# A change to a kernel

A Trainium2 kernel in raw Bass. Each change is traced through the code before it is run; then its result is given, and at the end why.

## The inputs

From the reference program:

~~~python
D_MODEL = 1024
BATCH = 1
SEQ = 512
DEPTH = 1
D_CONV = D_MODEL
CONV_K = 3
HEAD_DIM = 64
N_HEADS = D_MODEL // HEAD_DIM
N_KV_HEADS = 4
GROUP = N_HEADS // N_KV_HEADS
D_ATTN = N_HEADS * HEAD_DIM
D_KV = N_KV_HEADS * HEAD_DIM
WINDOW = 128
BLOCK = 128
ROPE_THETA = 10000.0
D_FF = 2816
N_MOD = 9
EPS = 1e-6
ADA_INIT = 0.5
NEG_INF = -1e30
IN_SPLITS = [D_CONV, D_CONV, D_CONV, D_ATTN, D_KV, D_KV, D_MODEL, D_MODEL]
IN_OFFSETS = [int(o) for o in np.cumsum(IN_SPLITS)[:-1]]
D_IN = int(sum(IN_SPLITS))
MIX_WIDTH = D_MODEL
NSA_WIDTH = MIX_WIDTH // 2
NSA_HEAD_DIM = 64
NSA_HEADS = NSA_WIDTH // NSA_HEAD_DIM
NSA_KV_HEADS = 2
NSA_GROUP = NSA_HEADS // NSA_KV_HEADS
NSA_KV_WIDTH = NSA_KV_HEADS * NSA_HEAD_DIM
CMP_STRIDE = 16
CMP_BLOCK = 2 * CMP_STRIDE
CMP_HIDDEN = 4 * NSA_HEAD_DIM
SEL_BLOCK = 64
N_SELECT = 16
WINDOW_2 = 512
Q_BLOCK = 128
FORCED_SCORE = 1.0e4
MLSTM_WIDTH = MIX_WIDTH - NSA_WIDTH
MLSTM_HEADS = 4
MLSTM_V_DIM = MLSTM_WIDTH // MLSTM_HEADS
def setup_inputs(seed=0):
    out = dict(first_inputs(seed))
    for name, value in second_inputs(seed + 1).items():
        if name != "x":
            out[name + "_2"] = value
    return out
def setup_inputs(seed=0):
    import zlib
    import numpy as np
    out = dict(_drawn_inputs(seed))
    spreads = {}
    factors = {'g_ffn1': 4.738,
     'sinks': 8.0,
     'g_ffn2': 4.909,
     'cmp_pos_k_2': 52.788,
     'cmp_pos_v_2': 7.582,
     'conv_b_2': 6.631,
     'mlstm_norm_2': 3.897,
     'mix_norm_post_2': 3.607,
     'xattn_norm_pre_2': 4.443,
     'mem_norm_2': 2.742,
     'xattn_norm_post_2': 13.285,
     'ffn_norm_pre_2': 11.202,
     'ffn_norm_post_2': 22.535}
    for name, (base, spread) in spreads.items():
        noise = np.random.default_rng([zlib.crc32(name.encode()), seed]).standard_normal(out[name].shape)
        drawn = base * np.exp(spread * noise) if base else spread * noise
        out[name] = __import__('jax').numpy.asarray(drawn.astype(out[name].dtype))
    for name, factor in factors.items():
        out[name] = (out[name] * factor).astype(out[name].dtype)
    return out
~~~

## The kernel

This version passes the check below. Parts that the changes do not touch are left out, as marked.

~~~python
from contextlib import ExitStack
import numpy as np
import concourse.bass as bass
from concourse import mybir
F32 = mybir.dt.float32
F32R = mybir.dt.float32r
ALU = mybir.AluOpType
ACT = mybir.ActivationFunctionType
AX = mybir.AxisListType.X
P = 128
S = 512
D = 1024
DT = D // P
NT = S // P
# ... lines 15 to 21 left out
BLOCK = P * DT * 2 * P
# ... lines 23 to 31 left out
STORED = (1, 0, 2, 3, 4, 6, 12, 13, 7, 14, 15, 5, 10, 11, 8, 9)
# ... lines 33 to 43 stand in the diff
def used(b):
# ... lines 45 to 55 left out
KAT, NCONST = {}, 0
# ... lines 57 to 59 left out
NDIST = S + P
class Joined:
    def __init__(self, first, second):
        self.first, self.second = first, second
# ... lines 64 to 66 left out
class Steps:
    def __init__(self, sem, names):
        self.sem, self.names, self.given = sem, names, 0
# ... lines 70 to 74 left out
    def at(self, name):
        return self.names.index(name) + 1
def build(nc, ten):
    ctx = ExitStack()
    with ctx:
        def sem(name):
            return ctx.enter_context(nc.semaphore(name))
        def alloc(stack, name, shape, dt=F32):
            return stack.enter_context(nc.sbuf_tensor(name, shape, dt))
# ... lines 84 to 86 left out
        mods = sb("mods", [P, 72])
        gains = sb("gains", [P, 5, DT])
        negsink = sb("negsink", [P, 16])
        c_act = sb("c_act", [P, DT])
        eps, warm = sb("eps", [P, 1]), sb("warm", [P, 1])
# ... lines 92 to 95 left out
        x = sb("x", [P, DT, S])
# ... lines 97 to 102 stand in the diff
        raw = [sb(f"raw{k}", [P, DT, 256]) for k in range(2)]
        w_hi = [sb(f"w_hi{k}", [P, DT, 256], F32R) for k in range(2)]
        w_lo = [sb(f"w_lo{k}", [P, DT, 256], F32R) for k in range(2)]
# ... lines 106 to 109 left out
        act32 = sb("act32", [P, 2, S])
        gained = [normed[0], normed[1], act32[:, 0, :], act32[:, 1, :]]
        normed2 = [buf.rearrange("p (a n) -> p a n", a=2) for buf in normed]
        square_pair = sb("square", [P, 2, S])
        square = [square_pair[:, k, :] for k in range(2)]
        sumsq = sb("sumsq", [P, S])
        consts = sb("consts", [P, NCONST])
        zeros = sb("zeros", [P, 256])
        ones = sb("ones", [P, P])
# ... lines 119 to 121 left out
        ps = ctx.enter_context(nc.psum_tensor("ps", [P, 8, S], F32))
# ... lines 123 to 129 left out
        with ExitStack() as s:
            selector = alloc(s, "selector", [97, NDIST])
# ... lines 132 to 145 stand in the diff
                ada_raw = [alloc(t, f"ada_raw{k}", [P, 2, D]) for k in range(2)]
                ada_acc = [alloc(t, f"ada_acc{k}", [P, D]) for k in range(2)]
# ... lines 148 to 209 left out
        with ExitStack() as s:
# ... lines 211 to 216 left out
            mem32 = [alloc(s, f"mem32_{k}", [P, MEM]) for k in range(2)]
# ... lines 218 to 225 stand in the diff
        def const(name, n=None):
            width = dict(CONSTS)[name] if n is None else n
            return consts[:, KAT[name]:KAT[name] + width]
# ... lines 229 to 235 stand in the diff
        block_done, block_used = sem("block_done"), sem("block_used")
        half_done, half_used = sem("half_done"), sem("half_used")
        ada_in = [sem("ada_in0"), sem("ada_in1")]
        ada_step, ada_sum = sem("ada_step"), sem("ada_sum")
# ... lines 240 to 243 left out
        sq_ready, sumsq_step = sem("sq_ready"), sem("sumsq_step")
        ms_ready, root_ready = sem("ms_ready"), sem("root_ready")
        rinv_ready, rstd_ready = sem("rinv_ready"), sem("rstd_ready")
        normed_ready, act32_ready, act_ready = sem("normed_ready"), sem("act32_ready"), sem("act_ready")
# ... lines 248 to 250 left out
        froot_ready, frinv_ready, fnorm_ready = sem("froot_ready"), sem("frinv_ready"), sem("fnorm_ready")
# ... lines 252 to 259 stand in the diff
        table_in = sem("table_in")
# ... lines 261 to 347 left out
        HALF = S // 2
# ... lines 349 to 374 left out
        def _(sp):
            def load(p, k, stored=None):
                at = 2 * p + k if stored is None else stored
                src = ten["weights"][bass.ds(at * BLOCK, BLOCK)]
                sp.dma_start(raw[k][:].rearrange("p t n -> p (t n)"),
                             src.rearrange("(p n) -> p n", p=P)).then_inc(raw_in[k], 16)
            def next_load(p, k, stored=None):
                sp.wait_ge(split_lo, 2 * p + k - 1)
                load(p, k, stored)
# ... lines 384 to 387 left out
            def next_ada(b, k):
# ... lines 389 to 415 stand in the diff
            next_ada(ADA_FIRST + 2, 0)
            sp.dma_start(consts[:, P:], ten["consts"][:, P:]).then_inc(consts_in, 16)
            for e, name in enumerate(("w2k", "w2v")):
                sp.dma_start(w2[:, e], ten[name].rearrange("(i p) n -> p i n", p=P)).then_inc(w2_in, 16)
# ... lines 420 to 442 left out
        def _(pe):
            norms, halves = [0], [0]
            def mm(out, lhsT, rhs, start=True, stop=True):
                return nc.tensor.matmul(out, lhsT, rhs, start=start, stop=stop)
# ... lines 447 to 496 left out
            def keep_warm(n, bank=6):
                for _ in range(n):
                    mm(ps[:, bank, 0:P], ones[:], zeros[:, 0:P])
            def add_columns(src, blocks=NT, stop=False):
                for i in range(blocks):
                    last = mm(ps[:, 4, i:i + 1], src[:, i * P:i * P + P], ones[:, 0:1], False,
                              stop and i == blocks - 1)
# ... lines 504 to 524 stand in the diff
                for i in range(blocks):
                    last = mm(ps[:, 5, i * P:i * P + P], rinv[:, i:i + 1].to_broadcast([P, P]), ident)
                last.then_inc(rstd_ready, 1)
                norms[0] += 1
            def stats(blocks=NT, begun=False):
# ... lines 530 to 532 left out
                spread(blocks)
# ... lines 534 to 540 stand in the diff
                    mm(ps[:, 4, NT + i:NT + i + 1], gsum[:, i * P:i * P + P], ones[:, 0:1], False, False)
# ... lines 542 to 548 stand in the diff
                last.then_inc(ms_ready, 1)
                pe.wait_ge(rinv_ready, nn + 1)
                for first, bank, ready in ((NT, 5, rstd_ready), (0, 7, final_ready)):
                    for i in range(NT):
                        last = mm(ps[:, bank, i * P:i * P + P],
                                  rinv[:, first + i:first + i + 1].to_broadcast([P, P]), ident)
                    last.then_inc(ready, 1)
# ... lines 556 to 562 stand in the diff
                    for i in range(NT):
                        at = e * NT + i
                        mm(ps[:, 4, at:at + 1], sums[:, i * P:i * P + P], ones[:, 0:1], False, False)
# ... lines 566 to 572 stand in the diff
                    for i in range(NT):
                        at = 2 * NT + i
                        last = mm(ps[:, 4, at:at + 1], xprod[e][:, i * P:i * P + P], ones[:, 0:1],
                                  False, e == 1 and i == NT - 1)
                last.then_inc(ms_ready, 1)
# ... lines 578 to 584 left out
            def two_blocks(b0, base, offset):
                for t in range(DT + 1):
                    for k, tile in ((0, t), (1, t - 1)):
                        if not 0 <= tile < DT:
                            continue
                        if tile == 0:
                            pe.wait_ge(split_lo, b0 + k + 1)
                            pe.wait_ge(block_used, b0 + k + 1 - offset)
                        pe.wait_ge(act_ready, base + tile + 1)
                        for u in range(2):
# ... lines 595 to 598 left out
                            last = mm(out, w_lo[k][:, tile, cut], act_hi[:, tile, :], False, tile == DT - 1)
# ... lines 600 to 625 stand in the diff
                    last = mm(ps[32 * c:32 * c + 32, 7, g * DT:g * DT + DT], quarter_sum[:],
                              ada_part[g % 2][:, c:32:4])
                last.then_inc(ada_sum, 1)
            def token_tail(b, tiles):
# ... lines 630 to 637 left out
                def sums(h, src, stop=False):
                    for i in range(2):
                        at = 2 * h + i
# ... lines 641 to 840 left out
                product(g1 - 1)
# ... lines 842 to 847 stand in the diff
                if pair >= 2:
                    pe.wait_ge(even_copied, pair - 1)
                    pe.wait_ge(odd_copied, pair - 1)
                k = 4 * (pair % 2)
                for first, end in ((0, S), (S, NDIST)):
                    for u in range(2):
                        rows = slice(64 * u, 64 * u + 33)
                        last = mm(ps[:, k + 2 * u + first // S, 0:end - first],
                                  relb[rows, 2 * pair + u, :], selector[rows, first:end])
# ... lines 857 to 868 stand in the diff
                last = mm(ps[:, 5, i * P:i * P + P], rinv[:, i:i + 1].to_broadcast([P, P]), ident)
            last.then_inc(rstd_ready, 1)
# ... lines 871 to 884 stand in the diff
                    out = ps[:, 2 * k + u, :]
                    mm(out, w_hi[k][:, t, cut], act_hi[:, t, :], t == 0, False)
                    mm(out, w_hi[k][:, t, cut], act_lo[:, t, :], False, False)
# ... lines 888 to 904 stand in the diff
            with pe.Fori(0, 6) as i:
# ... lines 906 to 1145 left out
        def _(act):
            norms = [0]
            count = {"normed": 0, "half": 0}
            def fn(out, in_, func=ACT.Copy, **kw):
                return nc.scalar.activation(out, in_, func, **kw)
            def wait(steps, name):
                act.wait_ge(steps.sem, steps.at(name))
            def hi(p, k):
                act.wait_ge(raw_in[k], 16 * (p + 1))
                act.wait_ge(block_done, 2 * p + k + 1)
                if isinstance(p, int) and 2 * p + k == AT["misc"]:
                    for half in range(2):
                        last = fn(gate_target(w_hi[k], half), gate_columns(raw[k], half))
                    last.then_inc(split_hi, 1)
                    return
                fn(w_hi[k][:], raw[k][:]).then_inc(split_hi, 1)
# ... lines 1162 to 1164 left out
            def squares(t, src, n=S):
                nn = norms[0]
                if t == 0:
                    if nn:
                        act.wait_ge(ms_ready, nn)
                    fn(sumsq[:, 0:n], src, ACT.Square).then_inc(sq_ready, 1)
                    norms[0] += 1
                    return
# ... lines 1173 to 1180 stand in the diff
                fn(root[:, 0:blocks], ps[:, 4, 0:blocks], ACT.Sqrt, bias=eps[:, 0:1],
                   scale=1.0 / D).then_inc(root_ready, 1)
            def prenorm(shift=None, first=0, end=DT, after=None):
                for t in range(first, end):
                    if after is not None and t:
                        after(t - 1)
                    act.wait_ge(normed_ready, count["normed"] + 1)
                    count["normed"] += 1
                    if shift is None:
                        fn(act_hi[:, t, :], gained[t % 4]).then_inc(act32_ready, 1)
                    else:
                        fn(act_hi[:, t, :], gained[t % 4], ACT.Identity,
                           bias=shift[:, t:t + 1]).then_inc(act32_ready, 1)
            def gained_squares(t, source, name="g_final", use=0):
                scale = col(name, t)
                if t == 0:
                    fn(gsum[:], source, ACT.Square, scale=scale).then_inc(gsq_ready, 1)
# ... lines 1198 to 1287 left out
            def attention(g0, g1, fill=None):
# ... lines 1289 to 1308 left out
                def hi_quarter(r):
                    m, quarter = divmod(r, 8)
                    if quarter < 4:
# ... lines 1312 to 1317 left out
                        if quarter == 3:
                            last.then_inc(split_hi, 1)
# ... lines 1320 to 1322 left out
                for g in range(g0, g1):
# ... lines 1324 to 1331 left out
                    if items[g] == ("sparse", 2, 3, 0):
# ... lines 1333 to 1340 stand in the diff
                act.wait_ge(brow_sum, pair + 1)
                k = 4 * (pair % 2)
# ... lines 1343 to 1376 stand in the diff
            prenorm(mods[:, 24:32])
# ... lines 1378 to 1567 left out
            for q in range(4):
                hi_next(AT["xq"] + q)
                pair = slice(2 * q, 2 * q + 2)
                fn(mn_hi[:, pair, :], kx[:, pair, :]).then_inc(qk_hi, 1)
# ... lines 1572 to 1579 left out
            fn(root[:, NT:], twosum[:, NT:], ACT.Sqrt, bias=eps[:, 0:1], scale=1.0 / D).then_inc(froot_ready, 1)
            prenorm()
# ... lines 1582 to 1587 stand in the diff
                    pool.wait_ge(sumsq_step, 5 * XPRE_NORM + t - 1)
                nc.gpsimd.tensor_tensor(sumsq[:], sumsq[:], square[t % 2][:], ALU.add).then_inc(sumsq_step, 1)
# ... lines 1590 to 1606 left out
            for t in range(4):
                pair = slice(2 * t, 2 * t + 2)
# ... lines 1609 to 1612 left out
        def _(dve):
# ... lines 1614 to 1618 left out
            def link(ins):
                ins.then_inc(v_step, 1)
                count["step"] += 1
                dve.wait_ge(v_step, count["step"])
            def lo(p, k):
                dve.wait_ge(split_hi, 2 * p + k + 1)
                if isinstance(p, int) and 2 * p + k == AT["misc"]:
# ... lines 1626 to 1628 left out
                    last.then_inc(split_lo, 1)
                    return
                v.tensor_tensor(w_lo[k][:], raw[k][:], w_hi[k][:].bitcast(F32),
                                ALU.subtract).then_inc(split_lo, 1)
# ... lines 1633 to 1637 left out
            def add_squares(t, n=S):
# ... lines 1639 to 1647 stand in the diff
                if t in (0, DT - 2, DT - 1):
# ... lines 1649 to 1653 left out
            def invert_root(blocks=NT):
                norms[0] += 1
                dve.wait_ge(root_ready, norms[0])
                v.reciprocal(rinv[:, 0:blocks], root[:, 0:blocks]).then_inc(rinv_ready, 1)
            def invert(blocks=NT):
                invert_root(blocks)
                dve.wait_ge(rstd_ready, norms[0])
# ... lines 1661 to 1670 left out
            def prenorm(gain, shift=None, begin=None):
                def low(t):
                    dve.wait_ge(act32_ready, count["act32"] - DT + t + 1)
                    high = act_hi[:, t, :].bitcast(F32)
                    if shift is None:
                        ins = v.tensor_tensor(act_lo[:, t, :], gained[t % 4], high, ALU.subtract)
                    else:
                        ins = v.scalar_tensor_tensor(out=act_lo[:, t, :], in0=gained[t % 4],
                                                     scalar=shift[:, t:t + 1], in1=high,
                                                     op0=ALU.add, op1=ALU.subtract)
                    ins.then_inc(act_ready, 1)
                count["act32"] += DT
                for t in range(DT):
                    if begin is not None and t == 1:
                        begin()
                        low(0)
                    if t >= 2 and (begin is None or t > 2):
                        low(t - 2)
                    v.scalar_tensor_tensor(out=gained[t % 4], in0=x[:, t, :], scalar=gain[:, t:t + 1],
                                           in1=ps[:, 5, :], op0=ALU.mult,
                                           op1=ALU.mult).then_inc(normed_ready, 1)
                low(DT - 2)
                low(DT - 1)
# ... lines 1694 to 1748 left out
            def ada_fold(g):
                dve.wait_ge(ada_step, DT * (g + 1))
                turned_sums = act32[:].rearrange("p a n -> p (a n)")
# ... lines 1752 to 1763 stand in the diff
                dve.wait_ge(ada_zero, g - 1)
            def ada_block(g, i, k):
                slot = ada_raw[k]
                dve.wait_ge(ada_in[k], 16 * (2 * g + i - 3))
                for u in range(2):
                    t = 4 * i + 2 * k + u
                    at = slice(t, t + 1) if isinstance(t, int) else bass.ds(t, 1)
                    dve.wait_ge(ada_step, DT * g + t)
# ... lines 1772 to 1807 stand in the diff
            def gain(i, scale, name):
# ... lines 1809 to 1811 left out
            def token_tail(b0, tiles):
                def add_y(i, m, h, sums, n=2):
                    dve.wait_ge(tail_done, i)
                    at = y[:, m:m + n, token_half(h)]
                    v.tensor_tensor(at, at, sums.rearrange("p (a n) -> p a n", a=n),
                                    ALU.add).then_inc(tail_used, 1)
                def sum_half(h):
                    at = sumsq[:, token_half(h)]
                    dve.wait_ge(tail_square, 3 if h else 1)
                    for u in range(2):
                        ins = v.tensor_tensor(at, at, tail_squares(2 * h)[:, u * HALF:u * HALF + HALF], ALU.add)
# ... lines 1823 to 1838 left out
                def add_half(h, m, at, n=2):
                    buf = gained[m // 2][:, (m % 2) * HALF:(m % 2 + n) * HALF]
                    out = x[:, m:m + n, token_half(h)]
                    dve.wait_ge(v_step, at)
# ... lines 1843 to 1849 left out
                dve.wait_ge(split_hi, b0 + 4)
                v.tensor_tensor(w_lo[1][:, 0:tiles, :], raw[1][:, 0:tiles, :],
# ... lines 1852 to 1858 stand in the diff
                invert_half(0)
# ... lines 1860 to 2036 left out
            v.memset(eps[:], EPS).then_inc(filled, 1)
            dve.wait_ge(filled, 1)
            dve.wait_ge(rel_in, 32)
# ... lines 2040 to 2048 left out
            for pair in range(4):
                dve.wait_ge(brow_sum, pair + 1)
                k = 4 * (pair % 2) + 2
# ... lines 2052 to 2057 stand in the diff
            v.tensor_tensor(quarter_sum[:], ada_part[0][:], ada_part[1][:],
# ... lines 2059 to 2087 stand in the diff
            modulation(3, 9)
# ... lines 2089 to 2426 left out
            def memory_block(q, between=None):
# ... lines 2428 to 2435 left out
                else:
                    v.tensor_copy(vx[:, :, 256 * (q - 4):256 * (q - 4) + 256],
                                  ps[:, 2 * (b % 2), :].rearrange("p (i n) -> p i n", n=256)) \
# ... lines 2439 to 2445 stand in the diff
                memory_block(q)
# ... lines 2447 to 2450 left out
            dve.wait_ge(rstd_ready, norms[0])
# ... lines 2452 to 2455 left out
            for q in range(4):
                b = AT["xq"] + q
                lo_next(b)
                pair = slice(2 * q, 2 * q + 2)
# ... lines 2460 to 2545 left out
def tiles(w):
    rows, n = w.shape
    out = np.zeros((P, DT, n), w.dtype)
    out[:, :rows // P] = w.reshape(rows // P, P, n).transpose(1, 0, 2)
    return out
def weight_blocks(a):
    blocks = []
    def add(*parts):
        blocks.append(np.concatenate([tiles(w) for w in parts], axis=2))
# ... lines 2555 to 2558 left out
        first = 0
# ... lines 2560 to 2604 left out
    ffn(a["w_gate_up_2"][0], a["w_down_2"][0])
# ... lines 2606 to 2614 stand in the diff
        part = np.asarray(vec).reshape(-1, P).T
# ... lines 2616 to 2657 left out
    half = buckets // 2
# ... lines 2659 to 2682 left out
    ten = {name: nc.dram_tensor(f"in_{name}", value.shape, F32, kind="ExternalInput").ap()
           for name, value in arrays.items()}
# ... lines 2685 to 2689 left out
~~~

## The check

Each version is built for the chip and then run in the instruction-level simulator with its race detector on. The run must end, and the outputs must be finite and agree with the reference within bounds. A version can fail by a data race, a semaphore race, a deadlock, NaN or inf, wrong values, a read of memory that it has not written, or a refusal by the build. The simulator fills memory that was never written with NaN and refuses most reads of bytes that still belong to an earlier tile.

## Change 1, to the kernel above

~~~diff
--- before.py
+++ after.py
@@ -33,11 +33,11 @@
 CMP = (AT["cmpk"], AT["cmpk"] + 1, AT["cmpv"], AT["cmpv"] + 1)
 ADA_BLOCKS = 9 * DT // 2
 ADA_FIRST = 8
-ADA_PIECES = tuple((1 - i % 2, i // 2) for i in range(ADA_FIRST))
+ADA_PIECES = ((1, 0), (0, 0), (1, 1), (0, 1))
 ROW_BANKS = (6, 4)
 WARM = 3
 START = 2
-XPRE_NORM = 6
+XPRE_NORM = 5
 SCORE_BANKS = (0, 1, 4, 5)
 def done(b):
     return b + START + 1
@@ -97,6 +97,9 @@
         with ExitStack() as s:
             tail_gain, tail_sq = alloc(s, "tail_gain", [P, DT, S]), alloc(s, "tail_sq", [P, 4, S])
         with ExitStack() as s:
+            alloc(s, "open_hole", [P, DT, S])
+            open_sq = alloc(s, "open_sq", [P, DT, S])
+        with ExitStack() as s:
             diag_tiles = alloc(s, "diag", [P, 4, S])
             diag = [diag_tiles[:, h, :] for h in range(4)]
         act_hi, act_lo = sb("act_hi", [P, DT, S], F32R), sb("act_lo", [P, DT, S], F32R)
@@ -132,14 +135,14 @@
             rel = alloc(s, "rel", [97, 8])
             relb = alloc(s, "relb", [97, 8, P])
             biasrow = [alloc(s, f"biasrow{h}", [P, NDIST]) for h in range(8)]
-            ada_rows = [alloc(s, f"ada_rows{k}", [P, 256]) for k in range(2)]
+            ada_rows = [alloc(s, f"ada_rows{k}", [P, S]) for k in range(2)]
         with ExitStack() as s:
             hid_hi, hid_lo = alloc(s, "hid_hi", [P, 8, S], F32R), alloc(s, "hid_lo", [P, 8, S], F32R)
             with ExitStack() as t:
-                ada_slots = [alloc(t, f"ada_slot{b}", [P, DT, 256]) for b in range(2)]
+                ada_slots = [alloc(t, "ada_slot0", [P, DT, S])]
             y = alloc(s, "y", [P, DT, S])
             with ExitStack() as t:
-                ada_slots += [alloc(t, f"ada_slot{b}", [P, DT, 256]) for b in range(2, 6)]
+                ada_slots += [alloc(t, f"ada_slot{b}", [P, DT, S]) for b in (1, 2)]
             with ExitStack() as t:
                 silu = [alloc(t, f"silu{k}", [P, S]) for k in range(2)]
                 prod = [alloc(t, f"prod{k}", [P, S]) for k in range(2)]
@@ -218,8 +221,8 @@
             with ExitStack() as t:
                 sc3 = [*(alloc(t, f"sc3_{k}", [P, 2, 256]) for k in range(2)), normed2[0]]
                 pt3 = [alloc(t, "pt3", [P, 2, 256]), normed2[1]]
-        ada_slots += ada_slots[0:2]
-        assert len(ada_slots) == ADA_FIRST
+        ada_slots.append(ada_slots[0])
+        assert len(ada_slots) == len(ADA_PIECES)
         scratch = nc.dram_tensor("bias_rows", (8, P, NDIST), F32, kind="Internal").ap()
         def col(name, i=0, n=1):
             return cols[:, CAT[name] + i:CAT[name] + i + n]
@@ -229,7 +232,7 @@
         ident = const("ident")
         x_in, cols_in, consts_in, w2_in = sem("x_in"), sem("cols_in"), sem("consts_in"), sem("w2_in")
         ident_in = sem("ident_in")
-        ada_first_in = [sem(f"ada_first_in{b}") for b in range(ADA_FIRST)]
+        ada_first_in = [sem(f"ada_first_in{b}") for b in range(len(ADA_PIECES))]
         sel_in, rel_in, mem_in = sem("sel_in"), sem("rel_in"), sem("mem_in")
         raw_in = [sem("raw_in0"), sem("raw_in1")]
         split_hi, split_lo = sem("split_hi"), sem("split_lo")
@@ -252,8 +255,9 @@
         scaled_ready = sem("scaled_ready")
         x_ready, mem_hi, mem_ready = sem("x_ready"), sem("mem_hi"), sem("mem_ready")
         silu_ready, hid_ready = sem("silu_ready"), sem("hid_ready")
-        first_hi, second_half = sem("first_hi"), sem("second_half")
-        rows_copied, columns_done, pair_mods = sem("rows_copied"), sem("columns_done"), sem("pair_mods")
+        early_hi, early_lo = sem("early_hi"), sem("early_lo")
+        open_act, open_dve, open_pool = sem("open_act"), sem("open_dve"), sem("open_pool")
+        rows_copied, columns_done, quad_mods = sem("rows_copied"), sem("columns_done"), sem("quad_mods")
         relb_ready, brow_sum = sem("relb_ready"), sem("brow_sum")
         even_copied, odd_copied = sem("even_copied"), sem("odd_copied")
         brow_out = sem("brow_out")
@@ -389,27 +393,26 @@
                 sp.wait_ge(ada_step, 2 * b - 2)
                 load_ada(b, k)
             def load_first(b):
-                if b >= 6:
-                    sp.wait_ge(ada_step, 2 * (b - 6) + 2)
-                sp.dma_start(ada_slots[b][:].rearrange("p t n -> p (t n)"),
-                             ten["ada"][b * BLOCK:(b + 1) * BLOCK].rearrange("(p n) -> p n", p=P)) \
-                    .then_inc(ada_first_in[b], 16)
-            for u in range(2):
-                sp.dma_start(rel[64 * u:64 * u + 32, :], ten["rel"]).then_inc(rel_in, 16)
-            sp.dma_start(selector[64:97, :], ten["selector"]).then_inc(sel_in, 16)
-            sp.dma_start(ident, ten["consts"][:, 0:P]).then_inc(ident_in, 16)
+                if b == 3:
+                    sp.wait_ge(ada_step, 4)
+                g, j = ADA_PIECES[b]
+                group = ten["ada"][4 * g * BLOCK:(4 * g + 4) * BLOCK]
+                group = group.rearrange("(b p u n) -> p b u n", b=4, p=P, u=2)
+                for u in range(2):
+                    sp.dma_start(ada_slots[b][:, u:DT:2, :],
+                                 group[:, :, u, S * j:S * j + S]).then_inc(ada_first_in[b], 16)
             sp.dma_start(x[:], ten["x"]).then_inc(x_in, 16)
-            load(0, 0)
             load_first(0)
             load_first(1)
+            load(0, 0)
             load(0, 1)
-            for b in range(2, ADA_FIRST):
-                load_first(b)
-            next_load(1, 0)
+            load_first(2)
+            load_first(3)
             sp.wait_ge(even_copied, 4)
             sp.wait_ge(odd_copied, 4)
             for h in range(8):
                 sp.dma_start(scratch[h], biasrow[h][:]).then_inc(brow_out, 16)
+            next_load(1, 0)
             next_load(1, 1)
             next_ada(ADA_FIRST, 0)
             next_ada(ADA_FIRST + 1, 1)
@@ -504,21 +507,21 @@
                 return last
             def begin_stats(blocks=NT):
                 mm(ps[:, 4, 0:blocks], zeros[:, 0:P], ones[:, 0:blocks], True, False)
-                pe.wait_ge(sumsq_step, 5 * (norms[0] + 1))
+                pe.wait_ge(sumsq_step, 5 * norms[0])
                 add_columns(sumsq, blocks)
             def begin_stats_alone():
                 nn = norms[0]
                 mm(ps[:, 4, 0:NT], zeros[:, 0:P], ones[:, 0:NT], True, False)
                 for t in range(6):
-                    pe.wait_ge(sq_ready, DT * nn + t + 1)
+                    pe.wait_ge(sq_ready, DT * (nn - 1) + t + 1)
                     last = add_columns(square[t % 2] if t else sumsq)
                     if t:
                         last.then_inc(sumsq_step, 1)
             def end_sums(blocks=NT):
                 nn = norms[0]
-                pe.wait_ge(sq_ready, DT * nn + DT - 1)
+                pe.wait_ge(sq_ready, DT * (nn - 1) + DT - 1)
                 add_columns(square[0], blocks)
-                pe.wait_ge(sq_ready, DT * nn + DT)
+                pe.wait_ge(sq_ready, DT * (nn - 1) + DT)
                 add_columns(square[1], blocks, stop=True).then_inc(ms_ready, 1)
             def spread(blocks=NT):
                 pe.wait_ge(rinv_ready, norms[0] + 1)
@@ -534,7 +537,7 @@
                 keep_warm(WARM)
             def begin_two_stats():
                 mm(ps[:, 4, 0:2 * NT], zeros[:, 0:P], ones[:, 0:2 * NT], True, False)
-                pe.wait_ge(sumsq_step, 5 * (norms[0] + 1))
+                pe.wait_ge(sumsq_step, 5 * norms[0])
                 add_columns(sumsq)
                 pe.wait_ge(gsum_step, 5)
                 for i in range(NT):
@@ -542,7 +545,7 @@
             def two_stats():
                 nn = norms[0]
                 for e in range(2):
-                    pe.wait_ge(sq_ready, DT * nn + DT - 1 + e)
+                    pe.wait_ge(sq_ready, DT * (nn - 1) + DT - 1 + e)
                     for i in range(NT):
                         last = mm(ps[:, 4, i:2 * NT:NT], square[e][:, i * P:i * P + P], gfinal2[:, e, :],
                                   False, e == 1 and i == NT - 1)
@@ -556,7 +559,7 @@
                 norms[0] += 1
             def begin_three_stats():
                 mm(ps[:, 4, 0:3 * NT], zeros[:, 0:P], ones[:, 0:3 * NT], True, False)
-                pe.wait_ge(sumsq_step, 5 * (norms[0] + 1))
+                pe.wait_ge(sumsq_step, 5 * norms[0])
                 pe.wait_ge(gsum_step, 10)
                 pe.wait_ge(xsum_ready, 1)
                 for e, sums in enumerate((sumsq, gsum, xsum)):
@@ -566,7 +569,7 @@
             def three_stats():
                 nn = norms[0]
                 for e in range(2):
-                    pe.wait_ge(sq_ready, DT * nn + DT - 1 + e)
+                    pe.wait_ge(sq_ready, DT * (nn - 1) + DT - 1 + e)
                     for i in range(NT):
                         mm(ps[:, 4, i:2 * NT:NT], square[e][:, i * P:i * P + P], xgain2[:, e, :], False, False)
                     pe.wait_ge(xprod_ready, e + 1)
@@ -600,26 +603,25 @@
                         if tile == DT - 1:
                             last.then_inc(block_done, 1)
             def ada_piece_rows(i):
-                pe.wait_ge(ada_first_in[i], 16)
+                pe.wait_ge(ada_first_in[i], 32)
                 if i >= 2:
                     pe.wait_ge(rows_copied, i - 1)
                 for r in range(2):
                     for c in range(4):
                         t = 4 * r + c
-                        last = mm(ps[32 * c:32 * c + 32, ROW_BANKS[i % 2], 0:256],
+                        last = mm(ps[32 * c:32 * c + 32, ROW_BANKS[i % 2], :],
                                   c_act[:, t:t + 1].to_broadcast([P, 32]), ada_slots[i][:, t, :],
                                   r == 0, r == 1)
-                    last.then_inc(ada_step, 1)
+                        if c % 2:
+                            last.then_inc(ada_step, 1)
             def ada_piece_columns(i):
                 pe.wait_ge(rows_copied, i + 1)
                 if i >= 2:
-                    pe.wait_ge(pair_mods, i // 2)
-                for u in range(2):
-                    at = ADA_PIECES[i][0] * DT + 2 * ADA_PIECES[i][1] + u
+                    pe.wait_ge(quad_mods, 1)
+                for u in range(4):
+                    at = ADA_PIECES[i][0] * DT + 4 * ADA_PIECES[i][1] + u
                     last = mm(ps[:, 7, at:at + 1], ada_rows[i % 2][:, u * P:u * P + P], quarter_sum[:, 0:1])
                 last.then_inc(columns_done, 1)
-                if i >= ADA_FIRST - 2:
-                    mm(ps[:, ROW_BANKS[i % 2], 0:P], ones[:], zeros[:, 0:P]).then_inc(ada_sum, 1)
             def ada_folded_columns(g):
                 pe.wait_ge(ada_folded, g - 1)
                 for c in range(4):
@@ -842,6 +844,8 @@
             for k in range(START):
                 pe.wait_ge(filled, 1)
                 mm(ps[:, 6, k:k + 1], ones[:], ones[:, 0:1]).then_inc(block_done, 1)
+            for _ in range(WARM + 2):
+                mm(ps[:, 7, 0:256], ones[:], zeros[:])
             pe.wait_ge(sel_in, 32)
             pe.wait_ge(relb_ready, 1)
             for pair in range(4):
@@ -857,12 +861,17 @@
                 last.then_inc(brow_sum, 1)
             pe.wait_ge(even_copied, 4)
             pe.wait_ge(odd_copied, 4)
-            begin_stats()
-            pe.wait_ge(sq_ready, DT)
-            add_columns(square[0])
-            add_columns(square[1], stop=True).then_inc(ms_ready, 1)
+            mm(ps[:, 4, 0:NT], zeros[:, 0:P], ones[:, 0:NT], True, False)
+            for t in (2, 3, 4):
+                pe.wait_ge(open_act, t + 1)
+                add_columns(open_sq[:, t, :])
+            pe.wait_ge(open_pool, 1)
+            add_columns(open_sq[:, 0, :])
+            pe.wait_ge(open_dve, 1)
+            add_columns(open_sq[:, 5, :], stop=True).then_inc(ms_ready, 1)
             pe.wait_ge(c_ready, 1)
             ada_piece_rows(0)
+            keep_warm(2, bank=3)
             pe.wait_ge(ident_in, 16)
             pe.wait_ge(rinv_ready, 1)
             for i in range(NT):
@@ -871,14 +880,17 @@
             norms[0] += 1
             pe.wait_ge(quarter_ready, 1)
             ada_piece_columns(0)
+            keep_warm(4, bank=3)
             ada_piece_rows(1)
             keep_warm(2, bank=3)
             ada_piece_columns(1)
-            keep_warm(2 * WARM, bank=3)
+            keep_warm(3 * WARM, bank=3)
             def early_tile(k, t):
                 if t == 0:
+                    pe.wait_ge(early_lo, k + 1)
+                    pe.wait_ge(block_used, k + 1)
+                if t == 4:
                     pe.wait_ge(split_lo, k + 1)
-                    pe.wait_ge(block_used, k + 1)
                 pe.wait_ge(act_ready, t + 1)
                 for u in range(2):
                     cut = slice(u * P, u * P + P)
@@ -888,17 +900,19 @@
                     last = mm(out, w_lo[k][:, t, cut], act_hi[:, t, :], False, t == DT - 1)
                 if t == DT - 1:
                     last.then_inc(block_done, 1)
-            for j in range(4):
-                early_tile(0, 2 * j)
-                if j < 3:
-                    ada_piece_rows(2 * j + 2)
-                    ada_piece_rows(2 * j + 3)
-                early_tile(0, 2 * j + 1)
-                if j < 3:
-                    ada_piece_columns(2 * j + 2)
-                    ada_piece_columns(2 * j + 3)
-                early_tile(1, 2 * j)
-                early_tile(1, 2 * j + 1)
+            for t in range(4):
+                early_tile(0, t)
+            ada_piece_rows(2)
+            early_tile(1, 0)
+            early_tile(1, 1)
+            ada_piece_rows(3)
+            ada_piece_columns(2)
+            early_tile(1, 2)
+            ada_piece_columns(3)
+            early_tile(1, 3)
+            for k in range(2):
+                for t in range(4, DT):
+                    early_tile(k, t)
             ffn(0, AT["ffn1"], 0)
             act = [(act_hi, act_lo)] * 2
             stats(begun=True)
@@ -1173,8 +1187,8 @@
                 nn -= 1
                 if t == DT - 2:
                     fn(warm[:], eps[:, 0:1], ACT.Sqrt)
-                if t >= 3 or nn:
-                    act.wait_ge(sumsq_step, 5 * nn + max(0, t - 2))
+                if t >= 3 or nn > 1:
+                    act.wait_ge(sumsq_step, 5 * (nn - 1) + max(0, t - 2))
                 fn(square[t % 2][:, 0:n], src, ACT.Square).then_inc(sq_ready, 1)
             def take_root(blocks=NT):
                 act.wait_ge(ms_ready, norms[0])
@@ -1333,8 +1347,12 @@
                         act.wait_ge(block_used, used(AT["mo"] + 1))
                         fn(mo[:], mo[:], ACT.Sigmoid).then_inc(ca.sem, ca.one("mo"))
                 outs(g1 - 1)
+            for u in range(2):
+                act.dma_start(rel[64 * u:64 * u + 32, :], ten["rel"]).then_inc(rel_in, 16)
+            act.dma_start(selector[0:33, :], ten["selector"]).then_inc(sel_in, 16)
+            act.dma_start(selector[64:97, :], ten["selector"]).then_inc(sel_in, 16)
             act.dma_start(cols[:], ten["cols"]).then_inc(cols_in, 16)
-            act.dma_start(selector[0:33, :], ten["selector"]).then_inc(sel_in, 16)
+            act.dma_start(ident, ten["consts"][:, 0:P]).then_inc(ident_in, 16)
             act.wait_ge(cols_in, 16)
             fn(c_act[:], col("c", 0, DT), ACT.Silu).then_inc(c_ready, 1)
             for pair in range(4):
@@ -1343,34 +1361,34 @@
                 fn(biasrow[2 * pair][:], ps[:, k:k + 2, :].rearrange("p a n -> p (a n)")[:, 0:NDIST]) \
                     .then_inc(even_copied, 1)
             act.wait_ge(x_in, 16)
-            for t in range(DT):
-                squares(t, x[:, t, :])
+            for t in range(5):
+                fn(open_sq[:, t, :], x[:, t, :], ACT.Square).then_inc(open_act, 1)
+            fn(warm[:], eps[:, 0:1], ACT.Sqrt)
+            norms[0] += 1
             take_root()
-            act.wait_ge(raw_in[0], 16)
-            for u in range(2):
-                half = slice(4 * u, 4 * u + 4)
-                fn(w_hi[0][:, half, :], raw[0][:, half, :]).then_inc(split_hi if u else first_hi, 1)
             def rows_out(i):
-                act.wait_ge(ada_step, 2 * i + 2)
+                act.wait_ge(ada_step, 4 * i + 4)
                 if i >= 2:
                     act.wait_ge(columns_done, i - 1)
-                fn(ada_rows[i % 2][:], ps[:, ROW_BANKS[i % 2], 0:256]).then_inc(rows_copied, 1)
-            def second_hi(u):
+                fn(ada_rows[i % 2][:], ps[:, ROW_BANKS[i % 2], :]).then_inc(rows_copied, 1)
+            def half_hi(k, u):
                 if u == 0:
-                    act.wait_ge(raw_in[1], 16)
+                    act.wait_ge(raw_in[k], 16)
                 half = slice(4 * u, 4 * u + 4)
-                fn(w_hi[1][:, half, :], raw[1][:, half, :]).then_inc(split_hi if u else second_half, 1)
+                fn(w_hi[k][:, half, :], raw[k][:, half, :]).then_inc(split_hi if u else early_hi, 1)
             rows_out(0)
             rows_out(1)
-            second_hi(0)
-            for j in range(4):
-                act.wait_ge(pair_mods, j + 1)
-                prenorm(mods[:, 0:8], first=2 * j, end=2 * j + 2)
-                if j == 0:
-                    second_hi(1)
-                if j < 3:
-                    rows_out(2 * j + 2)
-                    rows_out(2 * j + 3)
+            half_hi(0, 0)
+            act.wait_ge(quad_mods, 1)
+            prenorm(mods[:, 0:8], first=0, end=2)
+            half_hi(1, 0)
+            prenorm(mods[:, 0:8], first=2, end=4)
+            half_hi(0, 1)
+            half_hi(1, 1)
+            rows_out(2)
+            rows_out(3)
+            act.wait_ge(quad_mods, 2)
+            prenorm(mods[:, 0:8], first=4, end=DT)
             ffn(AT["ffn1"], x, second_split=True)
             take_root()
             act.wait_ge(mods_ready, 2)
@@ -1582,6 +1600,9 @@
             ffn(AT["ffn3"], y, second_split=True, tail=True)
         @block.gpsimd
         def _(pool):
+            pool.wait_ge(open_act, 2)
+            nc.gpsimd.tensor_tensor(open_sq[:, 0, :], open_sq[:, 0, :], open_sq[:, 1, :],
+                                    ALU.add).then_inc(open_pool, 1)
             def sum_square(t):
                 pool.wait_ge(sq_ready, DT * XPRE_NORM + t + 1)
                 if t > 1:
@@ -1639,9 +1660,9 @@
                 nn = norms[0]
                 if t in (0, DT - 2, DT - 1):
                     return
-                dve.wait_ge(sq_ready, DT * nn + t + 1)
+                dve.wait_ge(sq_ready, DT * (nn - 1) + t + 1)
                 if t > 1:
-                    dve.wait_ge(sumsq_step, 5 * nn + t - 1)
+                    dve.wait_ge(sumsq_step, 5 * (nn - 1) + t - 1)
                 v.tensor_tensor(sumsq[:, 0:n], sumsq[:, 0:n], square[t % 2][:, 0:n],
                                 ALU.add).then_inc(sumsq_step, 1)
             def add_gained(t, use=0):
@@ -1752,12 +1773,12 @@
                 v.transpose(turned_sums, ada_acc[g % 2][:]).then_inc(ada_turned, 1)
                 dve.wait_ge(ada_turned, g - 1)
                 if g >= 4:
-                    dve.wait_ge(ada_sum, g - 1)
+                    dve.wait_ge(ada_sum, g - 3)
                 v.tensor_reduce(ada_part[g % 2][:], turned_sums.rearrange("p (b i) -> p b i", i=32),
                                 AX, ALU.add).then_inc(ada_folded, 1)
             def ada_start(g):
                 if g < 4:
-                    dve.wait_ge(ada_sum, g - 1)
+                    dve.wait_ge(ada_step, 2 * DT)
                 else:
                     dve.wait_ge(ada_folded, g - 3)
                 v.memset(ada_acc[g % 2][:], 0.0).then_inc(ada_zero, 1)
@@ -1772,36 +1793,37 @@
                     v.scalar_tensor_tensor(out=ada_acc[g % 2][:], in0=slot[:, u, :],
                                            scalar=c_act[:, at], in1=ada_acc[g % 2][:],
                                            op0=ALU.mult, op1=ALU.add).then_inc(ada_step, 1)
-            def first_low(u):
-                dve.wait_ge(split_hi if u else first_hi, 1)
+            def half_low(k, u):
+                if u:
+                    dve.wait_ge(split_hi, k + 1)
+                else:
+                    dve.wait_ge(early_hi, k + 1)
                 half = slice(4 * u, 4 * u + 4)
-                ins = v.tensor_tensor(w_lo[0][:, half, :], raw[0][:, half, :],
-                                      w_hi[0][:, half, :].bitcast(F32), ALU.subtract)
-                if u == 1:
-                    ins.then_inc(split_lo, 1)
-            def second_low(u):
-                if u:
-                    dve.wait_ge(split_hi, 2)
-                else:
-                    dve.wait_ge(second_half, 1)
-                half = slice(4 * u, 4 * u + 4)
-                ins = v.tensor_tensor(w_lo[1][:, half, :], raw[1][:, half, :],
-                                      w_hi[1][:, half, :].bitcast(F32), ALU.subtract)
-                if u == 1:
-                    ins.then_inc(split_lo, 1)
-            def pair_modulation(j):
+                v.tensor_tensor(w_lo[k][:, half, :], raw[k][:, half, :], w_hi[k][:, half, :].bitcast(F32),
+                                ALU.subtract).then_inc(split_lo if u else early_lo, 1)
+            def quad_modulation(j):
                 dve.wait_ge(columns_done, 2 * j + 2)
-                pair = slice(2 * j, 2 * j + 2)
-                link(v.tensor_tensor(mods[:, 0:16].rearrange("p (g n) -> p g n", g=2)[:, :, pair],
-                                     ps[:, 7, 0:16].rearrange("p (g n) -> p g n", g=2)[:, :, pair],
-                                     col("b_ada", 0, 16).rearrange("p (g n) -> p g n", g=2)[:, :, pair],
+                quad = slice(4 * j, 4 * j + 4)
+                link(v.tensor_tensor(mods[:, 0:16].rearrange("p (g n) -> p g n", g=2)[:, :, quad],
+                                     ps[:, 7, 0:16].rearrange("p (g n) -> p g n", g=2)[:, :, quad],
+                                     col("b_ada", 0, 16).rearrange("p (g n) -> p g n", g=2)[:, :, quad],
                                      ALU.add))
-                v.scalar_tensor_tensor(out=gains[:, 0, pair], in0=mods[:, 8 + 2 * j:10 + 2 * j], scalar=1.0,
-                                       in1=col("g_ffn1", 2 * j, 2), op0=ALU.add,
-                                       op1=ALU.mult).then_inc(pair_mods, 1)
-                dve.wait_ge(pair_mods, j + 1)
+                v.scalar_tensor_tensor(out=gains[:, 0, quad], in0=mods[:, 8 + 4 * j:12 + 4 * j], scalar=1.0,
+                                       in1=col("g_ffn1", 4 * j, 4), op0=ALU.add,
+                                       op1=ALU.mult).then_inc(quad_mods, 1)
+                dve.wait_ge(quad_mods, j + 1)
+            def early_normed(t):
+                v.scalar_tensor_tensor(out=gained[t % 4], in0=x[:, t, :], scalar=gains[:, 0, t:t + 1],
+                                       in1=ps[:, 5, :], op0=ALU.mult,
+                                       op1=ALU.mult).then_inc(normed_ready, 1)
+            def early_low(t):
+                count["act32"] += 1
+                dve.wait_ge(act32_ready, count["act32"])
+                v.scalar_tensor_tensor(out=act_lo[:, t, :], in0=gained[t % 4],
+                                       scalar=mods[:, t:t + 1], in1=act_hi[:, t, :].bitcast(F32),
+                                       op0=ALU.add, op1=ALU.subtract).then_inc(act_ready, 1)
             def modulation(first, end):
-                dve.wait_ge(ada_sum, end)
+                dve.wait_ge(ada_sum, end - 2)
                 cut = slice(8 * first, 8 * end)
                 link(v.tensor_tensor(mods[:, cut], ps[:, 7, cut], col("b_ada", 8 * first, 8 * (end - first)),
                                      ALU.add))
@@ -1852,7 +1874,7 @@
                                 w_hi[1][:, 0:tiles, :].bitcast(F32), ALU.subtract).then_inc(split_lo, 1)
                 add_squares(2)
                 add_squares(3)
-                dve.wait_ge(sumsq_step, 5 * norms[0] + 3)
+                dve.wait_ge(sumsq_step, 5 * (norms[0] - 1) + 3)
                 add_y(1, 4, 0, ps[:, 0, :])
                 sum_half(0)
                 add_y(2, 6, 0, ps[:, 2, :])
@@ -2052,6 +2074,13 @@
                 v.tensor_copy(biasrow[2 * pair + 1][:],
                               ps[:, k:k + 2, :].rearrange("p a n -> p (a n)")[:, 0:NDIST]) \
                     .then_inc(odd_copied, 1)
+            dve.wait_ge(x_in, 16)
+            for t in (5, 6, 7):
+                last = v.tensor_tensor(open_sq[:, t, :], x[:, t, :], x[:, t, :], ALU.mult)
+            link(last)
+            link(v.tensor_tensor(open_sq[:, 5, :], open_sq[:, 5, :], open_sq[:, 6, :], ALU.add))
+            v.tensor_tensor(open_sq[:, 5, :], open_sq[:, 5, :], open_sq[:, 7, :],
+                            ALU.add).then_inc(open_dve, 1)
             dve.wait_ge(ident_in, 16)
             link(v.tensor_tensor(ada_part[0][:], ident[:, 0:32], ident[:, 32:64], ALU.add))
             link(v.tensor_tensor(ada_part[1][:], ident[:, 64:96], ident[:, 96:P], ALU.add))
@@ -2059,29 +2088,26 @@
                             ALU.add).then_inc(quarter_ready, 1)
             dve.wait_ge(cols_in, 16)
             v.tensor_scalar(negsink[:], col("sinks", 0, 16), -1.0, None, ALU.mult).then_inc(mods_ready, 1)
-            for t in range(DT):
-                add_squares(t)
             norms[0] += 1
             dve.wait_ge(root_ready, 1)
             v.reciprocal(rinv[:, 0:NT], root[:, 0:NT]).then_inc(rinv_ready, 1)
-            first_low(0)
-            first_low(1)
             dve.wait_ge(rstd_ready, 1)
-            for j in range(4):
-                pair_modulation(j)
-                for t in (2 * j, 2 * j + 1):
-                    v.scalar_tensor_tensor(out=gained[t % 4], in0=x[:, t, :], scalar=gains[:, 0, t:t + 1],
-                                           in1=ps[:, 5, :], op0=ALU.mult,
-                                           op1=ALU.mult).then_inc(normed_ready, 1)
-                for t in (2 * j, 2 * j + 1):
-                    count["act32"] += 1
-                    dve.wait_ge(act32_ready, count["act32"])
-                    v.scalar_tensor_tensor(out=act_lo[:, t, :], in0=gained[t % 4],
-                                           scalar=mods[:, t:t + 1], in1=act_hi[:, t, :].bitcast(F32),
-                                           op0=ALU.add, op1=ALU.subtract).then_inc(act_ready, 1)
-                if j == 0:
-                    second_low(0)
-                    second_low(1)
+            quad_modulation(0)
+            early_normed(0)
+            half_low(0, 0)
+            for t in range(1, 4):
+                early_normed(t)
+                early_low(t - 1)
+            early_low(3)
+            half_low(1, 0)
+            half_low(0, 1)
+            half_low(1, 1)
+            quad_modulation(1)
+            early_normed(4)
+            for t in range(5, DT):
+                early_normed(t)
+                early_low(t - 1)
+            early_low(DT - 1)
             dve.wait_ge(mods_ready, 1)
             dve.wait_ge(brow_out, 16 * 8)
             ffn(AT["ffn1"], gains[:, 3], ada=True, second_split=True)
@@ -2439,7 +2465,7 @@
                         .then_inc(block_used, 1)
             memory_block(0)
             invert()
-            assert norms[0] == XPRE_NORM, norms
+            assert norms[0] == XPRE_NORM + 1, norms
             for t in range(4):
                 scaled(t, "mixpost")
             for q in range(1, 4):
@@ -2606,9 +2632,7 @@
     assert len(blocks) == NB
     return np.stack(blocks).reshape(-1)
 def ada_blocks(w):
-    pieces = [tiles(w[:, g * D + 256 * j:g * D + 256 * j + 256]) for g, j in ADA_PIECES]
-    rest = w.reshape(DT // 2, 2, P, 9, D).transpose(3, 0, 2, 1, 4)[2:]
-    return np.concatenate([np.stack(pieces).reshape(-1), rest.reshape(-1)])
+    return np.ascontiguousarray(w.reshape(DT // 2, 2, P, 9, D).transpose(3, 0, 2, 1, 4)).reshape(-1)
 def columns(a):
     out = np.zeros((P, NCOL), np.float32)
     def put(name, vec):
~~~

### Trace

1. The hunks in order.
- Constants: `ADA_PIECES` becomes four (group, half) pairs; `XPRE_NORM` 6→5.
- SBUF: `open_hole` and `open_sq` before `act_hi`/`act_lo`; `ada_rows` to [P,512]; three `ada_slots` of [P,8,512], with a fourth entry aliasing slot 0.
- Semaphores: `early_hi`, `early_lo`, `open_act`, `open_dve`, `open_pool`, `quad_mods` arrive; `first_hi`, `second_half`, `pair_mods` go.
- SP: new first loads, and `rel`, `selector`, `ident` move to the ACT queue.
- PE: norm counts shifted by one, pieces of 512 columns, warm matmuls in bank 7, opening statistics from `open_sq`, new tile order.
- ACT, Pool, DVE: opening squares, half splits, quad modulation, shifted waits, `ada_sum` waits less 2.
- Host: `ada_blocks` uses one layout throughout.

2. Space. Selector 2560 + `rel` 32 + `relb` 4096 + `biasrow` 20480 + `ada_rows` 4096 = 31264 bytes, under the 32768 of `hid_hi` + `hid_lo`. So `ada_rows` stays below `ada_slot0`. Slot 0 takes 16 KiB under `y`, and slots 1 and 2 take 32 KiB after it, the same totals as the old slots. `open_hole` lies on `act_hi` and `open_sq` on `act_lo`, 16 KiB each. No growth at the peak appears. Semaphores: six added, three removed, `ada_first_in` 8→4, net one fewer.

3. Does `open_sq` still hold live data when `act_lo` is written? PE reads it, then increments `ms_ready`. ACT takes the root, DVE inverts, PE spreads with `rstd_ready`, and only then do `early_normed(0)` and `early_low(0)` follow. PE's waits on `open_act`, `open_pool` and `open_dve` also pull the writers into that chain. The aliasing is ordered.

4. Opening sum. ACT squares tiles 0 to 4 (`open_act` 1..5). Pool waits for 2 and adds 1 into 0. DVE squares 5, 6, 7 after `dve.wait_ge(x_in, 16)`; `link(last)` waits for the third, and VectorE is strict FIFO. The second link separates 5+=6 from 5+=7. PE adds tiles 2, 3, 4 at `open_act` 3, 4, 5, then 0, then 5. All eight squares count once. Bank 4 is opened by the zero matmul with start True, after `even_copied` and `odd_copied` reach 4.

5. Early warm matmuls read `zeros` and `ones` after `pe.wait_ge(filled, 1)`. `v.memset(eps[:], EPS).then_inc(filled, 1)` is printed; the memsets of `zeros` and `ones` are left out. No printed line places `zeros` after it. Bank 7 then gets only PE writes, in program order, until pair 1 overwrites it. ACT's `warm` read of `eps` follows `brow_sum`, hence `filled`.

6. Weight layout. The host gives (9, 4, P, 2, 1024); BLOCK = 128·8·256 = 262144 = 128·2·1024. Group g begins at 4gBLOCK. `group[:, :, u, S*j:S*j+S]` is [128,4,512], going to tiles `u:DT:2`, so tile 2b+u holds rows (2b+u)·128+p. Block 8 is group 2, block 0, as `load_ada` expects. Two DMAs per piece give 32, and `ada_piece_rows` waits for 32.

7. Pieces. Each gives `ada_step` +4 (c = 1, 3 for both r). Piece 0 ends at 4, piece 2 at 12, piece 3 at 16. `load_first(3)` overwrites slot 0 after `ada_step` 4; matmuls complete in order, so piece 0's reads are over. A 512-column fp32 output fills one bank exactly. The r=0 starts clear one quadrant each, so the four column groups do not clear one another's bits; the Trainium skill's PSUM page gives that zero region as bank × written quadrants.

8. Columns. Piece 0 writes columns 8..11 of bank 7, piece 1 0..3, piece 2 12..15, piece 3 4..7. `quad_modulation(0)` waits for `columns_done` 2 and reads quads 0..3 of both groups. Could PE write bank 7 during that read? `ada_piece_columns(2)` waits for `quad_mods` 1, which follows it. Row banks 6 and 4 are reused after `rows_copied` 1 and 2; `ada_rows[0]` after `columns_done` 1. Rows(1) enters bank 4 only after `rinv_ready`, past ACT's root read.

9. Later ada stream. `next_ada(8, 0)` waits for 14. `ada_raw0` lies 8 KiB past `y`, over slots 1 and 2, finished by 12; piece 3 reads slot 0. `ada_start(2)` waits for 16. With the two dummy increments gone, group 2's columns give `ada_sum` 1, group 8's give 7: `modulation(3, 9)` waits 7, `ada_fold(4)` waits 1. Both agree.

10. Deadlock trace. ACT: rows_out 0, 1, `half_hi(0,0)`, prenorm 0-1, `half_hi(1,0)`, prenorm 2-3, `half_hi(0,1)`, `half_hi(1,1)`, rows_out 2, 3. DVE: normed 0, `half_low(0,0)` with `early_hi` 1, normed 1 / low 0, normed 2 / low 1, normed 3 / low 2, low 3, then `early_hi` 2, `split_hi` 1 and 2. PE: tiles (0,0..3), rows(2) giving 12, tiles (1,0), (1,1), rows(3) giving 16, columns(2) at `rows_copied` 3, columns(3) at 4. ACT's rows_out(2) needs 12 and rows_out(3) 16, neither needing a later PE step. `quad_mods` 2 then frees prenorm 4-7. SP blocks at `ada_step` 4, then at the bias copies, and reaches `next_load(1, 0)` afterwards; the scratch stores precede the `split_lo` wait. No cycle.

11. Weight halves. Tiles 0..3 of block k wait for `early_lo` k+1 and tile 4 for `split_lo` k+1; each low half waits for its high half. `next_load(1, 0)` waits for `split_lo` 1, past both readers of `raw[0]`. `gained[0]` is rewritten by `early_normed(4)` after DVE has waited for `act32_ready` 4.

12. Shifted counts, second norm. ACT holds nn = 1 for t > 0: t=1, 2 need no wait, t=3 waits `sumsq_step` 1. DVE waits `sq_ready` t+1, PE waits 5, then 7 and 8. Third norm: ACT t=1 waits 5, PE waits 10. The mixed norm is index 6; Pool uses 8·5+t+1, and the assertion expects 6. `token_tail` uses 5·(norms−1)+3. Links: two removed net, two added. Unprinted waits on these semaphores cannot be checked.

13. Moved DMAs. `sel_in` still totals 32, `rel_in` 32, `ident_in` 16, with the same destinations; each waiter takes the full total.

14. No fault follows from the printed lines. The riskiest new access is `open_sq` on top of `act_lo`, closed by PE's `ms_ready` chain through `rstd_ready`; next is the `ada_slots[0]` reload, closed by `sp.wait_ge(ada_step, 4)`. The forecast is a pass, with residual doubt in the unprinted uses of shifted counters.

Verdict before the run: it passes the check (chance of passing: 88 in 100).

### Result

The version passed the check.

## Why change 1 passed

A near version deadlocked:

~~~text
DeadlockException: Deadlock detected!
simulate(): machine quiescent with 13 timeline(s) still parked — deadlock:
  Core 0: PL waits for DVE, DVE waits for PE, PE waits for PL.
  The program has branches, so an instruction said to be still to come may never run.
  Core 0: PL is stuck at I-10595 (TensorTensor, kernel.py:1613): scaled_ready (Sem150) is 0 and must be >= 1. DVE I-13937 (TensorScalarPtr, kernel.py:1718) would add 1, but comes 1635 instructions after I-11034, where DVE is stuck; 7 more instructions would add to it.
  Core 0: DVE is stuck at I-11034 (TensorReduce, kernel.py:1777): ada_sum (Sem123) is 2 and must be >= 3. PE I-1035 (Matmult, kernel.py:449) wou
~~~

From that version to this one:

~~~diff
--- before.py
+++ after.py
@@ -1774,5 +1774,5 @@
                 dve.wait_ge(ada_turned, g - 1)
                 if g >= 4:
-                    dve.wait_ge(ada_sum, g - 1)
+                    dve.wait_ge(ada_sum, g - 3)
                 v.tensor_reduce(ada_part[g % 2][:], turned_sums.rearrange("p (b i) -> p b i", i=32),
                                 AX, ALU.add).then_inc(ada_folded, 1)
~~~

The weak point is the numbering of `ada_sum`. The change drops the two increments that `ada_piece_columns` gave for its last two pieces, so groups 2 to 8 now give 1 to 7 instead of 3 to 9. Every wait for one of those group values falls by two; `ada_start` waited for the dropped increments themselves and now waits for `ada_step` 16.

`ada_fold(4)` rewrites `ada_part[0]`, which the column matmuls of group 2 read. It therefore needs group 2's increment, value 1, and `dve.wait_ge(ada_sum, g - 3)` asks for exactly that.

The near version kept `g - 1`, which is 3 at g = 4. Groups 2 and 3 give 2, and the third increment comes from group 4's own columns. Those wait in PE at `pe.wait_ge(ada_folded, g - 1)`, again 3, and only the `tensor_reduce` of `ada_fold(4)` supplies it.

The message shows this state: DVE stuck at a TensorReduce, I-11034, with `ada_sum` 2 and required 3. Pool's line is complete: it waits for `scaled_ready`, which DVE would give only 1635 instructions later, so Pool is held by DVE. The first line says that PE waits for Pool, but the PE detail is cut off, so the wait at which PE stands is not shown; that it too is a consequence is likely. Before the change the same `g - 1` was right, because the two piece increments made group 2's value 3. The deciding rule comes from the code: the target must be at least the running count of the increment it needs, and not a count that only the waiting engine's own later work can supply. `modulation(3, 9)` waits for `end - 2` = 7, the group 8 value.

On a chip. No chip run of this version is shown, and a pass in the simulator leaves that open.

The trace in hindsight. The forecast was right. Step 9 decided it: it recounted `ada_sum` as 1 after group 2 and 7 after group 8, and matched `ada_fold(4)` and `modulation(3, 9)` to them. That is the line on which the near version deadlocked, though step 14 ranked other accesses as riskier.

Step 9 is false in "over slots 1 and 2". `ada_raw0` is 8 KiB and starts 8 KiB past `y`'s end, so it ends at 16 KiB and covers only the second half of slot 1. The wait for 14 still covers it.

Steps 5 and 12 left doubts on unprinted lines: the memset of `zeros` and other uses of the shifted counters. The pass settles these for the simulator.

To carry over. When a change removes increments from a semaphore that later stages also count, renumber each remaining increment by its stage and check every wait target against it, especially one guarding a buffer reused two groups later.
